# A change to a kernel

A Trainium2 kernel in Tile. Each change is traced through the code before it is run; then its result is given, and at the end why.

## The inputs

From the reference program:

~~~python
D_MODEL = 1024
BATCH = 1
SEQ = 256
DEPTH = 1
GRID_W = 64
CTX_LEN = 256
HEAD_DIM = D_MODEL // 16
A_HEADS = 4
B_HEADS = 4
C_HEADS = 8
A_WIDTH = A_HEADS * HEAD_DIM
B_WIDTH = B_HEADS * HEAD_DIM
C_WIDTH = C_HEADS * HEAD_DIM
MIX_WIDTH = A_WIDTH + B_WIDTH + C_WIDTH
HGRN_CHUNK = 16
HGRN_F_FLOOR = 1e-20
RWKV_W_RANK = 64
RWKV_A_RANK = 64
RWKV_G_RANK = 128
RWKV_LN_EPS = 64e-5
NA_WIN_ROWS = 8
NA_WIN_COLS = 16
NA_COL_BLOCK = 16
NA_KEY_COLS = NA_COL_BLOCK + NA_WIN_COLS
ROPE_THETA = 10000.0
N_GROUPS = 4
EXPERTS_PER_GROUP = 8
TOP_K_IN_GROUP = 2
D_EXPERT = 512
EPS = 1e-6
NEG_INF = -1e30
A_PROJ = 5 * A_WIDTH
B_PROJ = 3 * B_WIDTH + 2 * RWKV_W_RANK + 2 * RWKV_A_RANK + RWKV_G_RANK
C_PROJ = 3 * C_WIDTH
P_TOTAL = A_PROJ + B_PROJ + C_PROJ
kernel_name = 'hybrid_diffusion_trunk'
~~~

The reference program's inputs, by name, type and shape:

~~~text
x: float32 [1, 256, 1024]
c: float32 [1, 1024]
ctx: float32 [1, 256, 1024]
c_ctx: float32 [1024]
norm1_gain: float32 [1, 1024]
norm2_gain: float32 [1, 1024]
w_ada: float32 [1, 1024, 6144]
b_ada: float32 [1, 6144]
w_in: float32 [1, 1024, 3968]
w_out: float32 [1, 1024, 1024]
hgrn_lb_logits: float32 [2, 1, 256]
hgrn_gn_gain: float32 [1, 4, 64]
rwkv_mu: float32 [1, 1152]
rwkv_w0: float32 [1, 2, 256]
rwkv_w_up: float32 [1, 2, 64, 256]
rwkv_a0: float32 [1, 2, 256]
rwkv_a_up: float32 [1, 2, 64, 256]
rwkv_g_up: float32 [1, 128, 256]
rwkv_kk_scale: float32 [1, 256]
rwkv_k_a: float32 [1, 256]
rwkv_r_k: float32 [1, 4, 64]
rwkv_ln_gain: float32 [1, 256]
rwkv_ln_bias: float32 [1, 256]
na_q_gain: float32 [1, 64]
na_k_gain: float32 [1, 64]
na_rpb: float32 [1, 8, 15, 31]
w_router_group: float32 [1, 1024, 4]
b_router_group: float32 [1, 4]
w_router_expert: float32 [1, 1024, 32]
b_router_expert: float32 [1, 32]
w_exp_gate: float32 [1, 4, 8, 1024, 512]
w_exp_up: float32 [1, 4, 8, 1024, 512]
w_exp_down: float32 [1, 4, 8, 512, 1024]
~~~

## The kernel

This version passes the check below. Parts that the changes do not touch are left out, as marked.

~~~python
from contextlib import ExitStack
import math
import numpy as np
import concourse.bass as bass
import concourse.tile as tile
from concourse import mybir
from concourse._compat import with_exitstack
F32 = mybir.dt.float32
F32R = mybir.dt.float32r
U8 = mybir.dt.uint8
I32 = mybir.dt.int32
AF = mybir.ActivationFunctionType
ALU = mybir.AluOpType
AX = mybir.AxisListType
PSUM = bass.MemoryType.PSUM
T = 256
D = 1024
KB = 8
KAPPA = math.exp(-0.5)
HCOLS = 8192
UNIT = 512
NUNIT = 3
GR_SIZE = HCOLS + NUNIT * 2 * UNIT
RING = 3072
SCR = 1536
G_SIZE = 41472
WORK = G_SIZE - RING - SCR
ODD = 3840
PAIR = 6144
MORE = 5120
NPAIR = 16
SLOT = 64
A_Q, A_FF, A_FB, A_I, A_G = 0, 256, 512, 768, 1024
B_R, B_K, B_V, B_WD, B_AD, B_GD = 1280, 1536, 1792, 2048, 2176, 2304
C_Q, C_K, C_V = 2432, 2944, 3456
PP = {}
# ... lines 37 to 42 left out
PPW = _off
CC = {}
# ... lines 45 to 49 left out
CCW = _off
class Region:
    def __init__(self, tile_, lo, hi, ring=True):
        self.tile, self.lo, self.hi, self.at, self.ring = tile_, lo, hi, lo, ring
        self.used, self.freed, self.clock = [], {}, 0
    def gaps(self):
        edges = [self.lo] + [x for u in self.used for x in u] + [self.hi]
        return [(a, b) for a, b in zip(edges[::2], edges[1::2]) if b > a]
# ... lines 58 to 76 left out
    def fits(self, *sizes):
        kept = list(self.used)
        try:
            for n in sizes:
                a = self.find(n)
                if a is None:
                    return False
                self.used.append((a, a + n))
                self.used.sort()
            return True
        finally:
            self.used = kept
    def release(self, a, b):
        self.clock += 1
        for c in range(a // 256, (b + 255) // 256):
            self.freed[c] = self.clock
class Buf:
    def __init__(self, regions, n):
# ... lines 95 to 105 left out
        r.at = a + w
        self.ap = r.tile[:, a:a + n]
    def free(self):
        self.region.used.remove(self.key)
        self.region.release(*self.key)
ENGINES = "VSPED"
LATENCY = dict(V=0.1, S=0.1, P=0.1, E=0.1)
LOG = {}
SLACK = 4
BURST, SHARE = 4, 0.45
SETS = {AF.Sigmoid: 0, AF.Tanh: 0, AF.Exp: 1, AF.Ln: 1}
class Clock:
    TICK = 3.413
    def __init__(self):
        self.at = dict.fromkeys(ENGINES, 0.0)
        self.table = [None, 0.0, 0.0]
        self.array, self.gaps = np.zeros(4), dict(V=[], S=[], P=[])
        self.data, self.busy, self.done, self.on = {}, {}, 0.0, True
    def span(self, ap):
        w = ap.ap[0][0]
        lo = hi = ap.offset % w
        for step, n in ap.ap[1:]:
            lo, hi = lo + min(step * (n - 1), 0), hi + max(step * (n - 1), 0)
        d = self.data.get(ap.tensor.name)
        if d is None:
            d = self.data[ap.tensor.name] = np.zeros((3, w))
        return d[:, lo:hi + 1]
    def written(self, *aps):
        return max(self.span(ap)[0].max() for ap in aps)
    def cost(self, e, f, out, ins, t):
        n = 1
        for x in (ins[0] if f == "tensor_reduce" else out).shape[1:]:
            n *= x
        psum = any(x.space == PSUM for x in (out, *ins))
        small = sum(1 for x in ins if len(x.shape) == 2 and x.shape[1] == 1) if n > 1 else 0
        if e == "V":
# ... lines 142 to 153 left out
    def run(self, e, f, out, ins, func=None):
        t, o, me = self.at["E"] if e == "E" else 0.0, self.span(out), ENGINES.index(e)
        for d, w in ((o, True), *((self.span(x), False) for x in ins)):
            own = d[2] == me
            t = max(t, np.where(own, (d[0] + 0.12) * (e != "E"), d[0] + LATENCY[e]).max())
# ... lines 159 to 184 left out
    def behind(self):
        t = self.at["E"] / self.TICK
        return self.busy.get(int(t), 0) < 4200 * (t - int(t))
    def place(self, e, t, d):
        gaps = self.gaps[e]
        for n, (a, b) in enumerate(gaps):
            s = max(t, a)
            if s + d <= b:
# ... lines 193 to 198 left out
        self.at[e] = s + d
        return s, s + d
    def load(self, out, e):
        d = self.span(out)
        t = d.shape[1] * 512 / 360e3
        d[0], d[2] = max(self.at["D"] if e == "Y" else 0.0, d[:2].max() + 2.0, self.at["E"] + 2.0) + t, 4
        self.at["D"] = d[0].max() if e == "Y" else self.at["D"] + t
class Timed:
    def __init__(self, engine, name, clock):
        self.engine, self.name, self.clock = engine, name, clock
    def __getattr__(self, f):
        call = getattr(self.engine, f)
        def both(*a, **kw):
            aps = [x for x in (*a, *kw.values()) if isinstance(x, bass.AP)]
            i = call(*a, **kw)
            if not self.clock.on:
                return i
            if f == "dma_start":
                if aps[0].space != bass.MemoryType.DRAM:
                    self.clock.load(aps[0], self.name)
                return i
            LOG[getattr(i, 'ins', i).name] = (self.name, *self.clock.run(self.name, f, aps[0], aps[1:], a[2] if f == "activation" else None), f, *[(str(x.dtype), tuple(x.shape)) for x in aps[1:3]])
            return i
        return both
@with_exitstack
def trunk_kernel(ctx: ExitStack, tc: tile.TileContext, t, dbg=None, stop=None):
    nc = tc.nc
    clock = Clock()
    V, S, P, E, Y = (Timed(e, n, clock) for e, n in ((nc.vector, "V"), (nc.scalar, "S"), (nc.gpsimd, "P"), (nc.tensor, "E"),
                                                            (nc.sync, "Y")))
    dbg = dbg or (lambda *a: None)
    big = ctx.enter_context(tc.tile_pool(name="big", bufs=1))
    psp = ctx.enter_context(tc.tile_pool(name="psp", bufs=1, space=PSUM))
    G = big.tile([128, G_SIZE], F32, name="G")
    lvl = big.tile([128, 8, 128], U8, name="lvl")
    nmax = big.tile([128, 1], I32, name="nmax")
    odd = Region(G, 0, ODD, ring=False)
    work = Region(G, ODD, WORK, ring=False)
    scr = Region(G, WORK, WORK + SCR)
    ring = Region(G, WORK + SCR, G_SIZE)
    rpool_cm = tc.tile_pool(name="rpool", bufs=1)
    rpool = rpool_cm.__enter__()
    GR = rpool.tile([128, GR_SIZE], F32R, name="GR")
    rreg = Region(GR, 0, GR_SIZE)
    regions = {"piece": [ring]}
    ordered = tc.manual_schedule(engines={mybir.EngineType.PE})
    ordered.__enter__()
    more, pools = [], [work]
    def buf(n):
        return Buf(([] if n >= 128 else [odd]) + (more if work in pools else []) + pools, n)
    def obuf(n):
        return Buf([odd], n)
    def sbuf(n):
        return Buf([scr], n)
    def rbuf(n):
        return Buf([rreg], n)
    banks = {}
    state = {"next": 0, "held": 0, "limit": 0, "early": None}
    def ps(tag="rw"):
        n = {"pj": 4, "rw": 2, "hg": 2}[tag]
        p = psp.tile([128, 512], F32, name=tag, tag=tag, bufs=n)
        old = banks.setdefault(tag, [])
        if len(old) >= n:
            clock.span(p)[1] = clock.span(old[-n]).max()
        old.append(p)
        return p
    held, run = [None], [0.0, False]
    def mm(out, l, r, start=True, stop=True, **kw):
        follow(E.matmul(out, l, r, start=start, stop=stop, **kw))
    def tp(out, in_):
        follow(E.transpose(out, in_, ident))
    def follow(i):
        i = getattr(i, "ins", i)
        if dense[0]:
            while len(thin) > 1 and thin[1][0] <= now() - SLACK:
                thin.pop(0)
            if thin and thin[0][0] <= now() - SLACK:
                order(i, thin[0][1])
        else:
            thin.append((now(), i))
    thin, dense = [], [False]
    streams, flags = [], set()
    def now():
        return clock.at["E"]
    class Stream:
        def __init__(self, gen, rank, dense=False):
            self.gen, self.rank, self.dense, self.ready, self.block = gen, rank, dense, 0.0, None
            streams.append(self)
    def room(*sizes):
        return lambda: any(r.fits(*sizes) for r in pools)
    def flag(*names):
        return lambda: all(n in flags for n in names)
# ... lines 291 to 330 left out
    def in_set(which, ins):
        i = getattr(ins, "ins", ins)
        if tables["set"] != which:
            if tables["group"]:
                end = tables["group"][-1]
                for o in tables["group"][:-1]:
                    order(end, o)
                tables["last"] = end
            tables["set"], tables["group"] = which, []
        if tables["last"] is not None:
            order(i, tables["last"])
        tables["group"].append(i)
    def order(later, earlier):
        tc.add_manual_dep(later, earlier.name,
                          mybir.DependencyInfo(mybir.DependencyClass.NoSync, mybir.DependencyReason.DATA),
                          reason="function table")
    def sig(out, in_, **kw):
        in_set("sigmoid", S.activation(out, in_, AF.Sigmoid, **kw))
    def tanh(out, in_):
        in_set("sigmoid", S.activation(out, in_, AF.Tanh))
    def exp(out, in_, **kw):
        in_set("exp", S.activation(out, in_, AF.Exp, **kw))
    def ln(out, in_):
        in_set("exp", S.activation(out, in_, AF.Ln))
# ... lines 355 to 361 left out
    S.dma_start(ccb.ap, t["cc"])
    def pp(n):
        return ppb.ap[:, PP[n][0]:PP[n][1]]
    def cc(n):
        return ccb.ap[:, CC[n][0]:CC[n][1]]
    ident, ones = cc("ident"), cc("ones")
# ... lines 368 to 370 left out
    def ada_piece(k, c):
        pieces.append((("ada", k, c), [(t["w_ada"][k * 128:(k + 1) * 128, c * 1024:(c + 1) * 1024], 0)], (2, 512)))
# ... lines 373 to 400 left out
    def pump(limit=None):
        if limit is not None:
            state["limit"] = limit
        while state["next"] < len(pieces):
            key, srcs, shape = pieces[state["next"]]
            n = shape[0] * shape[1]
            if state["held"] + n > state["limit"] or all(r.find(n) is None for r in regions["piece"]):
                return
            b = Buf(regions["piece"], n)
            b.view = b.ap.rearrange("p (k c) -> p k c", k=shape[0])
            for src, o in srcs:
                dst = b.view if len(srcs) == 1 else b.view[:, :, o:o + src.shape[2]]
                Y.dma_start(b.ap if len(src.shape) == 2 else dst, src)
            b.ready = clock.at["D"]
            loaded[key] = b
            state["held"] += n
            state["next"] += 1
    def piece(key):
        return loaded[key].view
    def done(key):
        b = loaded.pop(key)
        b.free()
        state["held"] -= b.n
        pump()
    early = state["early"] = buf(4096)
    regions["piece"].append(Region(early.region.tile, early.key[0], early.key[1]))
    pump(RING + 4096)
    lvb = buf(1024)
    S.dma_start(lvb.ap, t["lvl"])
    P.tensor_copy(lvl.rearrange("p l t -> p (l t)"), lvb.ap)
    lvb.free()
    def newton_rsqrt(v, r, w):
        ln(w, v)
        exp(r, w, scale=-0.5)
        V.tensor_tensor(w, r, r, op=ALU.mult)
        V.tensor_tensor(w, w, v, op=ALU.mult)
        V.tensor_scalar(w, w, -0.5, 1.5, op0=ALU.mult, op1=ALU.add)
        V.tensor_tensor(r, r, w, op=ALU.mult)
# ... lines 439 to 442 left out
    V.memset(scb.ap, 0.0)
    cv = pp("c").rearrange("p (k m) -> p k m", k=8)
    sgc = sm[:, 16:32].rearrange("p (k m) -> p k m", k=8)
    sig(sgc, cv)
# ... lines 447 to 454 left out
    for j, src in ((0, c_tok), (1, x_tok)):
        for i in range(2):
            V.tensor_scalar(src[:, i], src[:, i], sm[:, 12 + 2 * j + i:13 + 2 * j + i], None, op0=ALU.mult)
    ada = {}
    def loaded_piece(*key):
        yield lambda: key in loaded
        yield max(0.0, loaded[key].ready - now())
    def condition(g):
        p = ps("pj")
        for k in range(KB):
            ws = []
            for h in range(2):
                key = ("ada", k, 2 * g + h)
                yield from loaded_piece(*key)
                ws.append(piece(key))
# ... lines 470 to 475 left out
        ada[g] = buf(512)
        S.dma_start(ada[g].ap, t["brow"][:, g])
        V.tensor_tensor(ada[g].ap, p, ada[g].ap, op=ALU.add)
    hTb = buf(4096)
    hT = hTb.ap.rearrange("p (k t) -> p k t", k=8)
    def turn():
        yield
        for k in range(KB):
            p = ps()
            for j, src in ((0, c_tok), (1, x_tok)):
                for i in range(2):
                    tp(p[:, j * 256 + i * 128:j * 256 + i * 128 + 128], src[:, i, k * 128:(k + 1) * 128])
            if k % 2:
                S.activation(hT[:, k], p, AF.Copy)
            else:
                V.tensor_copy(hT[:, k], p)
            yield
# ... lines 493 to 514 left out
    def low_part(k):
        (P if k % 3 == 2 else V).tensor_tensor(hl[:, k], hT[:, k], hh[:, k].bitcast(F32), op=ALU.subtract)
# ... lines 517 to 527 left out
    ALLT, LAT = slice(0, 512), slice(256, 512)
    nunit = [0]
    def project(name, outs):
        for k in range(KB):
# ... lines 532 to 547 left out
            if state["early"] is not None and not regions["piece"][-1].used:
                state["early"].free()
                state["early"] = None
    def blk(i):
        return slice(i * 128, i * 128 + 128)
    def seq(p):
        return p.rearrange("p (s c r) -> p s r c", r=4, c=64)
    def rc_(ap):
        return ap.rearrange("p (s r c) -> p s r c", r=4, c=64)
# ... lines 557 to 567 left out
    def shifted(p, m, dsts):
        n = len(dsts)
        pd = pads[npad[0] % 4]
        npad[0] += 1
        mid = pd[:, 0:n, 1:257]
        S.activation(mid.rearrange("p s (r c) -> p s r c", r=4), seq(p), AF.Copy)
        tmp = sbuf(n * 256)
        P.tensor_tensor(seg(tmp.ap), pd[:, 0:n, 0:256], pd[:, 0:n, 2:258], op=ALU.add)
        for s_, dst in enumerate(dsts):
            V.tensor_scalar(dst, pd[:, s_, 1:257], om[:, m:m + 1], None, op0=ALU.mult)
            V.scalar_tensor_tensor(dst, tmp.ap[:, s_ * 256:(s_ + 1) * 256], hm[:, m:m + 1], dst, op0=ALU.mult, op1=ALU.add)
        tmp.free()
    def runs(ap):
        return [ap[:, s_ * 256:(s_ + 1) * 256] for s_ in range(ap.shape[1] // 256)]
# ... lines 582 to 589 left out
    def quad(name, toks):
        ps_ = [ps("pj") for _ in toks]
        outs = [(p[:, 0:tk.stop - tk.start], tk, blk(i), True) for i, (p, tk) in enumerate(zip(ps_, toks))]
        yield from project(name, outs)
        return [o[0] for o in outs]
# ... lines 595 to 605 left out
        for hp in range(2):
            shifted(p4[hp], 2 + hp, runs(kc[:, hp]))
        for hp in range(2):
# ... lines 609 to 611 left out
        for hp in range(2):
# ... lines 613 to 625 left out
    def mix_rows(k0, n):
        b = buf(n * 256)
        mixb.append(b)
        for k in range(n):
            mix[k0 + k] = b.ap[:, k * 256:(k + 1) * 256]
        return b.ap.rearrange("p (k t) -> p k t", k=n)
    W = [{}, {}]
    HJ = ((0, 0), (1, 1), (0, 1), (1, 0))
    half = lambda i: slice(i * 64, i * 64 + 64)
    B4 = lambda m, n: cc(m)[:, None, :].to_broadcast([128, n, 64])
# ... lines 636 to 650 left out
    def rwkv_decays(d, hp):
        w = W[d]
        sg = w["sg", hp]
        cu, we, wi, rr = buf(512), buf(512), buf(512), buf(256)
        V.tensor_tensor_scan(cu.ap, cc("reset"), sg.ap, 0.0, ALU.mult, ALU.add)
        P.tensor_tensor(we.ap, cu.ap, sg.ap, op=ALU.subtract)
        exp(wi.ap, cu.ap, scale=KAPPA)
        exp(w["wc"][:, hp], cu.ap[:, 63::64], scale=-KAPPA)
        exp(rr.ap, cu.ap[:, 256:512], scale=-KAPPA)
        exp(we.ap, we.ap, scale=-KAPPA)
        w["dec", hp] = cu, we, wi, rr
# ... lines 662 to 664 left out
        for hp in range(2):
# ... lines 666 to 668 left out
        for hp in range(2):
# ... lines 670 to 674 left out
        V.tensor_tensor(kkb.ap, kkb.ap, lnb.ap, op=ALU.mult)
# ... lines 676 to 679 left out
        for hp in range(2):
# ... lines 681 to 696 left out
    def rwkv_chunk(d, hp):
# ... lines 698 to 700 left out
        L = Lb.ap.rearrange("p (d a s) -> p d a s", d=2, a=16)[:, d]
# ... lines 702 to 707 left out
        kt, at, qt = cu, ag, we
        V.tensor_tensor(kt.ap, kd.ap, wi.ap, op=ALU.mult)
        V.tensor_tensor(seg(ag.ap), seg(ag.ap), o(kk[:, hp]), op=ALU.mult)
        V.tensor_tensor(at.ap, ag.ap, wi.ap, op=ALU.mult)
# ... lines 712 to 731 left out
        pl = [ps("hg"), ps("hg")]
# ... lines 733 to 752 left out
        pn = [ps("hg"), ps("hg")]
# ... lines 754 to 768 left out
    def rwkv_inverse():
        L = Lb.ap.rearrange("p (a s) -> p a s", a=32)
        Bb, Xb, tb = buf(1024), buf(1024), buf(512)
        Bi = Bb.ap.rearrange("p (j i) -> p j i", j=32)
        X = Xb.ap.rearrange("p (i j) -> p i j", i=32)
# ... lines 774 to 788 left out
        Z = W[0]["Z"].ap.rearrange("p (a t) -> p a t", a=32)
        XN = XNb.ap.rearrange("p (a j) -> p a j", a=32)
        U = Ub.ap.rearrange("p (a j) -> p a j", a=32)
# ... lines 792 to 827 left out
    def rwkv_solve(d, hp):
        w = W[d]
        vtd, wc = w["vt"], w["wc"]
        Z = W[0]["Z"].ap.rearrange("p (d a t) -> p d a t", d=2, a=16)[:, d]
        A2 = w["A2"].ap.rearrange("p (g c d) -> p g c d", g=2, c=8)
        WB = w["WB"].ap.rearrange("p (g c d) -> p g c d", g=2, c=8)
        ghv = w["rh", hp].ap.rearrange("p (a c) -> p a c", a=8)
        for hf in range(2):
            p = ps("hg")
# ... lines 837 to 846 left out
        pj = [ps(), ps()]
# ... lines 848 to 861 left out
            V.tensor_tensor(A2[:, hp, 2 * f + j:7:2], pv_[:, 0, f:n], B4("eye2", n - f), op=ALU.add)
# ... lines 863 to 866 left out
    def rwkv_states(d, hp):
        w = W[d]
        wc = w["wc"]
        A2 = w["A2"].ap.rearrange("p (g c d) -> p g c d", g=2, c=8)
        WB = w["WB"].ap.rearrange("p (g c d) -> p g c d", g=2, c=8)
        for c in range(1, 7):
            p = ps("hg")
            for h in range(2):
                mm(p[half(h), 0:64], A2[half(h), hp, c], WB[half(h), hp, c - 1])
            V.scalar_tensor_tensor(WB[:, hp, c], p[:, 0:64], wc[:, hp, c:c + 1], WB[:, hp, c], op0=ALU.mult, op1=ALU.add)
            yield
    def rwkv_output(d, hp):
        w = W[d]
        vtd = w["vt"]
        WB = w["WB"].ap.rearrange("p (g c d) -> p g c d", g=2, c=8)
# ... lines 882 to 908 left out
        py = ps()
# ... lines 910 to 918 left out
    def then(gen, name):
        yield from gen
        flags.add(name)
# ... lines 922 to 927 left out
        for hp in range(2):
# ... lines 929 to 933 left out
        for hp in range(2):
            Stream(rwkv_chunk(0, hp), 0.1 + 0.1 * hp)
        yield from rwkv_values(1)
        for hp in range(2):
# ... lines 938 to 959 left out
        for hp in range(2):
# ... lines 961 to 969 left out
    def headsum(src, dst, scale, add):
        p = ps()
        mm(p, cc("bd"), src)
        V.tensor_scalar(dst, p, scale, add, op0=ALU.mult, op1=ALU.add)
    def rsqrt(ap):
        ln(ap, ap)
        exp(ap, ap, scale=-0.5)
    def to_mix(k, a, b):
        m = mix_rows(k, 2)
        for z in range(2):
            V.tensor_tensor(m[:, z].rearrange("p (c r) -> p r c", r=4), a[:, z].rearrange("p (r c) -> p r c", r=4),
                            b[:, z].rearrange("p (r c) -> p r c", r=4), op=ALU.mult)
# ... lines 982 to 985 left out
        for hp in range(2):
# ... lines 987 to 990 left out
        for hp in range(2):
# ... lines 992 to 994 left out
        V.tensor_tensor(yb.ap, yb.ap, t1.ap, op=ALU.subtract)
# ... lines 996 to 1002 left out
        V.tensor_tensor(yb.ap, yb.ap, t2.ap, op=ALU.mult)
        for hp in range(2):
            V.tensor_scalar(y[:, hp], y[:, hp], pp("lng")[:, hp:hp + 1], pp("lnb")[:, hp:hp + 1], op0=ALU.mult, op1=ALU.add)
        V.tensor_tensor(yb.ap, yb.ap, ksb.ap, op=ALU.add)
# ... lines 1007 to 1010 left out
    hg = {}
    def hgrn_project():
        def four(n):
            hg[n] = buf(1024)
            hg[n].v = hg[n].ap.rearrange("p (g t) -> p g t", g=4)
        hg["four"] = four
        one = lambda ap: ap.rearrange("p (r c) -> p r c", r=4)
# ... lines 1018 to 1028 left out
        it = [hg[n].ap.rearrange("p (i c) -> p i c", i=2) for n in ("ic", "il")]
        q = hg["q"].ap.rearrange("p (h t) -> p h t", h=2)
        tmp = [sbuf(512), sbuf(512)]
        for hp in range(2):
            S.activation(rc_(tmp[hp].ap), seq(p4[2 + hp]), AF.Copy)
        for hp in range(2):
            S.activation(rc_(q[:, hp]), seq(p4[hp]), AF.Copy)
        def turn_i():
            yield
            for hp in range(2):
                p = ps("hg")
                for i in range(4):
                    tp(p[:, blk(i)], tmp[hp].ap[:, blk(i)])
                pv_ = p.rearrange("p (s i c) -> p s i c", s=2, i=2)
                for s_ in range(2):
                    S.activation(it[s_][:, :, blk(hp)], pv_[:, s_], AF.Copy)
                tmp[hp].free()
                yield
            flags.add("it")
        Stream(turn_i(), 0.9)
    def gates_a():
        p2 = yield from quad("ga", [LAT] * 2)
        late["gab"], sgb = buf(512), buf(512)
        late["ga"] = late["gab"].ap.rearrange("p (h t) -> p h t", h=2)
        for hp in range(2):
            S.activation(rc_(late["ga"][:, hp]), seq(p2[hp]), AF.Copy)
        sig(sgb.ap, late["gab"].ap)
        P.tensor_tensor(late["gab"].ap, late["gab"].ap, sgb.ap, op=ALU.mult)
        sgb.free()
        flags.add("ga")
    def hgrn():
# ... lines 1060 to 1064 left out
        V.tensor_tensor(lbv, lbv, oml, op=ALU.mult)
        V.tensor_tensor(lbv, lbv, lbv, op=ALU.subtract)
        V.tensor_scalar(oml, lbv, -1.0, 1.0, op0=ALU.mult, op1=ALU.add)
        yield room(1024, 1024, 1024, 512)
        hg["four"]("kc")
        hg["four"]("kl")
        for a, b in (("kc", "fc"), ("kl", "fl")):
            sig(hg[a].ap, hg[b].ap, scale=-1.0)
            sig(hg[b].ap, hg[b].ap)
        for a, b in (("kc", "fc"), ("kl", "fl")):
            for g in range(4):
                V.tensor_scalar(hg[b].v[:, g], hg[b].v[:, g], oml[:, g:g + 1], lbv[:, g:g + 1], op0=ALU.mult, op1=ALU.add)
# ... lines 1077 to 1080 left out
        ex = exb.ap.rearrange("p (g t) -> p g t", g=4)
        one255 = cc("ones")[:, 0:1].to_broadcast([128, 255])
        P.memset(ex[:, 0:2, 255:256], 1.0)
        P.memset(ex[:, 2:4, 0:1], 1.0)
# ... lines 1085 to 1092 left out
        kd_ = buf(512)
        kd2 = kd_.ap.rearrange("p (h t) -> p h t", h=2)
        fl, kl = hg["fl"].v, hg["kl"].v
        P.tensor_tensor(kd2, kl[:, 0:2], kl[:, 2:4], op=ALU.add)
        yield
        yield flag("it")
        it = [hg[n].ap.rearrange("p (i c) -> p i c", i=2) for n in ("ic", "il")]
        q = hg["q"].ap.rearrange("p (h t) -> p h t", h=2)
        yield room(1024, 512, 1024, 512)
        kstb, sbdb = buf(1024), buf(512)
        kst = kstb.ap.rearrange("p (g i c) -> p g i c", g=4, i=2)
        for hf in range(2):
            p = ps("hg")
            for g in range(2):
                for i in range(2):
                    tp(p[:, (2 * g + i) * 128:(2 * g + i) * 128 + 128], ex[:, 2 * hf + g, i * 128:(i + 1) * 128])
            S.activation(kst[:, 2 * hf:2 * hf + 2], p.rearrange("p (g i c) -> p g i c", g=2, i=2), AF.Copy)
        exb.free()
        scd = buf(1024)
        SD = scd.ap.rearrange("p (r i h t) -> p r i h t", r=2, i=2, h=2)
        pp2 = [ps("hg"), ps("hg")]
        for i in range(2):
            for hp in range(2):
                for r in range(2):
                    mm(pp2[r][:, (2 * i + hp) * 128:(2 * i + hp) * 128 + 128], kd2[half(r), hp, blk(i)], q[half(r), hp, blk(i)])
        for r in range(2):
            V.tensor_tensor(SD[:, r].rearrange("p i h t -> p (i h) t"), pp2[r].rearrange("p (a t) -> p a t", a=4),
                            ident[:, None, :].to_broadcast([128, 4, 128]), op=ALU.mult)
        qpb = buf(512)
        QP, QB = qpb.ap.rearrange("p (h t) -> p h t", h=2), q
        KS, KBk = kl[:, 0:2], kl[:, 2:4]
        V.tensor_tensor(QP, q, fl[:, 0:2], op=ALU.mult)
        V.tensor_tensor(QB, q, fl[:, 2:4], op=ALU.mult)
        sbd = sbdb.ap.rearrange("p (g c) -> p g c", g=4)
        P.memset(sbdb.ap, 0.0)
        p = ps("hg")
        for g in range(4):
            for i in range(2):
                mm(p[:, g * 128:(g + 1) * 128], kst[:, g, i], it[0][:, i, (g % 2) * 128:(g % 2) * 128 + 128],
                   start=(i == 0), stop=(i == 1))
        pv_ = p.rearrange("p (g c) -> p g c", g=4)
        for h in range(2):
            S.activation(sbd[half(h), :, half(h)], pv_[half(h), :, half(h)], AF.Copy)
        kstb.free()
        kd_.free()
        hg["ic"].free()
        yield room(512, 512)
        tfb, tbb = buf(512), buf(512)
        tots = [fl[:, 0:2], fl[:, 2:4]]
        yield
        for l in range(8):
            h = 1 << l
            pp2 = [ps("hg"), ps("hg")]
            views = [x.rearrange("p (i h t) -> p i h t", i=2, h=2) for x in pp2]
            for i in range(2):
                for hp in range(2):
                    if l < 7:
                        for z, (kx, qx) in enumerate(((KS, QP), (KBk, QB))):
                            for r in range(2):
                                rhs = qx[half(r), hp, blk(i)].rearrange("p (b u h) -> p b u h", u=2, h=h)[:, :, 1 - z]
                                out_ = views[r][:, i, hp].rearrange("p (b u h) -> p b u h", u=2, h=h)[:, :, 1 - z]
                                mm(out_, kx[half(r), hp, blk(i)], rhs)
                    else:
                        kx, qx = ((KS, QP), (KBk, QB))[i]
                        for r in range(2):
                            mm(views[r][:, i, hp], kx[half(r), hp, blk(i)], qx[half(r), hp, blk(1 - i)])
            nb = 256 // (2 * h)
            for z, (kx, qx) in enumerate(((KS, QP), (KBk, QB))):
                tot = tots[z]
                qv = qx.rearrange("p g (b u h) -> p g b u h", u=2, h=h)
                kv = kx.rearrange("p g (b u h) -> p g b u h", u=2, h=h)
                tv = tot.rearrange("p g (b u) -> p g b u", u=2)
                bs = [128, 2, nb, h]
                if l < 7:
                    V.tensor_tensor(kv[:, :, :, z], kv[:, :, :, z], tv[:, :, :, 1 - z:2 - z].to_broadcast(bs), op=ALU.mult)
                V.tensor_tensor(qv[:, :, :, 1 - z], qv[:, :, :, 1 - z], tv[:, :, :, z:z + 1].to_broadcast(bs), op=ALU.mult)
                if l < 7:
                    nt = (tfb, tbb)[z].ap[:, (l % 2) * 256:(l % 2) * 256 + 2 * nb].rearrange("p (g b) -> p g b", g=2)
                    V.tensor_tensor(nt, tv[:, :, :, 0], tv[:, :, :, 1], op=ALU.mult)
                    tots[z] = nt
            for r in range(2):
                flat = pp2[r].rearrange("p (a t) -> p a t", a=4)
                if l < 7:
                    V.copy_predicated(SD[:, r].rearrange("p i h t -> p (i h) t"),
                                      lvl[:, l][:, None, :].to_broadcast([128, 4, 128]), flat)
                else:
                    S.activation(SO[:, r].rearrange("p i h t -> p (i h) t"), flat, AF.Copy)
            yield
            if l == 6:
                yield room(1024)
                sco = buf(1024)
                SO = sco.ap.rearrange("p (r i h t) -> p r i h t", r=2, i=2, h=2)
        po = ps("hg")
        for hp in range(2):
            pv_ = po[:, hp * 256:(hp + 1) * 256]
            mm(pv_, sbd[:, hp], QP[:, hp], start=True, stop=False)
            mm(pv_, sbd[:, 2 + hp], QB[:, hp], start=False, stop=False)
            for i in range(2):
                for r in range(2):
                    mm(pv_[half(r), blk(i)], it[1][:, i, half(2 * hp + r)], SD[:, r, i, hp], start=False, stop=False)
                for r in range(2):
                    mm(pv_[half(r), blk(1 - i)], it[1][:, i, half(2 * hp + r)], SO[:, r, i, hp], start=False, stop=(i == 1))
        ob, t1 = buf(512), buf(512)
        S.activation(ob.ap, po, AF.Copy)
        S.activation(t1.ap, po, AF.Square)
        for b in (tfb, tbb, scd, sco, sbdb, qpb, hg["fl"], hg["kl"], hg["il"], hg["q"]):
            b.free()
        yield
        headsum(t1.ap, t1.ap, 1.0 / 64, 1e-6)
        rsqrt(t1.ap)
        o3 = ob.ap.rearrange("p (h t) -> p h t", h=2)
        t3 = t1.ap.rearrange("p (h t) -> p h t", h=2)
        for hp in range(2):
            V.scalar_tensor_tensor(o3[:, hp], o3[:, hp], pp("gn")[:, hp:hp + 1], t3[:, hp], op0=ALU.mult, op1=ALU.mult)
        yield flag("ga")
        to_mix(0, o3, late["ga"])
# ... lines 1209 to 1213 left out
    def na_rotations():
        na["rt"] = buf(512)
        rt = na["rt"].ap.rearrange("p (w z i c) -> p w z i c", w=2, z=2, i=2)
        cos, sin = cc("cos").rearrange("p (i c) -> p i c", i=2), cc("sin").rearrange("p (i c) -> p i c", i=2)
        for w, n in ((0, "qg"), (1, "kg")):
            gn_ = pp(n)
            P.tensor_tensor(rt[:, w, 0], cos, gn_[:, None, :].to_broadcast([128, 2, 64]), op=ALU.mult)
            for z in range(2):
                P.tensor_tensor(rt[:, w, 1, :, z * 32:z * 32 + 32], sin[:, :, z * 32:z * 32 + 32],
                                gn_[:, None, (1 - z) * 32:(1 - z) * 32 + 32].to_broadcast([128, 2, 32]), op=ALU.mult)
        return rt
    def normed(xs, w, toks):
# ... lines 1226 to 1229 left out
        for z in range(n):
            sb_ = sbuf(512)
            S.activation(sb_.ap, xs[z].ap, AF.Square)
            V.tensor_reduce(ms[:, 8 * z:8 * z + 8], sb_.ap.rearrange("p (h c) -> p h c", h=8), axis=AX.X, op=ALU.add)
            sb_.free()
        V.tensor_scalar(ms, ms, 1.0 / 64, 1e-6, op0=ALU.mult, op1=ALU.add)
# ... lines 1236 to 1255 left out
            pt = ps("hg")
# ... lines 1257 to 1265 left out
            ps_ = [ps("pj") for i in toks]
# ... lines 1267 to 1294 left out
    def attend(n):
# ... lines 1296 to 1303 left out
        nb = na["nb"].ap.rearrange("p (i h k) -> p i h k", i=2, h=8)
        qT, kT, vn = na["q"], na["k"], na["v"]
        p = [ps("pj"), ps("pj")]
# ... lines 1307 to 1323 left out
        PT = [buf(512), buf(512)]
        for r in range(2):
            pt = ps("pj")
            for z, c0 in enumerate((0, 128, a)):
                tp(pt[:, blk(z)], pb_[r].ap[:, c0:c0 + 128])
            mm(pt[tail, 384:512], pb_[r].ap[:, b:b + 32], ident, tile_position=(0, tail.start))
            S.activation(PT[r].ap[:, 0:384], pt[:, 0:384], AF.Copy)
            V.tensor_copy(PT[r].ap[tail, 384:512], pt[tail, 384:512])
# ... lines 1332 to 1334 left out
        po = ps("hg")
        hs = [half(2 * g + r) for r in range(2)]
        for z, vi in enumerate((0, 1, 2 + t0)):
            for r in range(2):
                mm(po[half(r), 0:128], vn[vi][:, hs[r]], PT[r].ap[:, blk(z)], start=(z == 0), stop=False)
        for r in range(2):
            mm(po[half(r), 0:128], vn[2 + tt_][tail, hs[r]], PT[r].ap[tail, 384:512], start=False, stop=True,
               tile_position=(tail.start, r * 64))
        V.tensor_copy(mix[4 + g][:, tq], po[:, 0:128])
        for r in range(2):
            PT[r].free()
        flags.add(("values", n))
    def attention():
        yield flag("proj", ("normed", 0), ("normed", 1))
        yield
        for n in range(8):
            Stream(attend(n), 2.0 + 0.01 * n)
        yield flag(*[("values", n) for n in range(8)])
        for b in (na["qb"], *na["kb"], *na["vb"], na["nb"], na["rt"]):
            b.free()
    def close_projections():
        rpool_cm.__exit__(None, None, None)
        gpool = ctx.enter_context(tc.tile_pool(name="gpool", bufs=1))
        G2 = gpool.tile([128, GR_SIZE], F32, name="G2")
        more.append(Region(G2, 0, MORE, ring=False))
        regions["piece"] = [ring, Region(G2, MORE, GR_SIZE)]
        pump(RING + GR_SIZE - MORE)
    mod = [None] * 4
    modb = [None] * 4
    def spread(g):
        for n in (2 * g - 2, 2 * g - 1):
            yield room(1024, 1024)
            modb[n] = buf(1024)
            mod[n] = modb[n].ap
            for hf in range(2):
                c = 2 * (n % 2) + hf
                r_ = slice(32 * c, 32 * c + 32)
                p = ps("pj")
                mm(p, cc("sel")[r_], ada[g].ap[r_], tile_position=(32 * c, 0))
                S.activation(mod[n][:, hf * 512:(hf + 1) * 512], p, AF.Copy)
                yield 0.0
        ada[g].free()
    def project_out():
        nonlocal xb, x_tok
        yield room(2048, 1024)
        xb = buf(2048)
        x_tok = xb.ap.rearrange("p (i d) -> p i d", i=2)
        n2b = buf(1024)
        S.dma_start(n2b.ap, t["n2"].to_broadcast([128, 1024]))
        V.scalar_tensor_tensor(mod[2], mod[2], 1.0, n2b.ap, op0=ALU.add, op1=ALU.mult)
        n2b.free()
        S.dma_start(x_tok, t["x"].rearrange("(i p) d -> p i d", p=128))
        yield flag("hgrn")
        yield from out_blocks((0, 1), range(2))
        for i in range(2):
            yield flag(*[("values", 4 * i + g) for g in range(4)])
            yield from out_blocks((4, 5, 6, 7), (i,))
        yield flag("rwkv")
        yield from out_blocks((2, 3), range(2))
    def out_blocks(ks, tiles):
# ... lines 1395 to 1397 left out
        for i in tiles:
            for hf in range(2):
                hs = slice(hf * 512, hf * 512 + 512)
                p = ps("pj")
                for k in ks:
                    mm(p, mix[k][:, i * 128:(i + 1) * 128], piece(("wo", k))[:, 0, hs], start=(k == ks[0]), stop=(k == ks[-1]))
                tmp = sbuf(512)
                V.tensor_tensor(tmp.ap, p, mod[0][:, hs], op=ALU.mult)
                (V if last else P).tensor_tensor(x_tok[:, i, hs], x_tok[:, i, hs], tmp.ap, op=ALU.add)
                tmp.free()
# ... lines 1408 to 1431 left out
    def prefetch():
        yield flag("rwkv", "mods")
        late["h2b"], late["yab"] = buf(2048), buf(2048)
        pools.remove(work)
        hand_over(PAIR)
# ... lines 1437 to 1450 left out
    plog = ps("hg")
# ... lines 1452 to 1463 left out
        for hf in range(2):
# ... lines 1465 to 1478 left out
    def rt_(n):
        a = rtb.ap[:, ro[0]:ro[0] + 2 * n].rearrange("p (i c) -> p i c", i=2)
        ro[0] += 2 * n
        return a
# ... lines 1483 to 1486 left out
    def first_max(x, n, oh):
        m, eq, mi = rt_(1), rt_(n), rt_(1)
        V.tensor_reduce(m, x, axis=AX.X, op=ALU.max)
        V.tensor_tensor(eq, x, m.to_broadcast([128, 2, n]), op=ALU.is_equal)
        V.scalar_tensor_tensor(eq, eq, -64.0, io[:, None, 0:n].to_broadcast([128, 2, n]), op0=ALU.mult, op1=ALU.add)
        V.tensor_reduce(mi, eq, axis=AX.X, op=ALU.min)
        V.tensor_tensor(oh, eq, mi.to_broadcast([128, 2, n]), op=ALU.is_equal)
        return m
# ... lines 1495 to 1498 left out
    V.tensor_tensor(ge, gl, gm.to_broadcast([128, 2, 4]), op=ALU.subtract)
    exp(ge, ge)
    V.tensor_reduce(gw, ge, axis=AX.X, op=ALU.add)
# ... lines 1502 to 1513 left out
    V.tensor_tensor(e2, m2, m1, op=ALU.subtract)
    exp(e2, e2)
    V.tensor_scalar(w1, e2, 1.0, None, op0=ALU.add)
    V.reciprocal(w1, w1)
    V.tensor_tensor(w1, w1, gw, op=ALU.mult)
    V.tensor_tensor(w2, e2, w1, op=ALU.mult)
    s8 = rt_(8)
    V.tensor_tensor(s8, oh1, oh2, op=ALU.add)
    V.tensor_tensor(oh1, oh1, w1.to_broadcast([128, 2, 8]), op=ALU.mult)
    V.tensor_tensor(oh2, oh2, w2.to_broadcast([128, 2, 8]), op=ALU.mult)
    V.tensor_tensor(oh1, oh1, oh2, op=ALU.add)
    comb, selm, rk = rt_(32), rt_(32), rt_(32)
    V.tensor_tensor(v4(comb), be(oh1), bg(ohg), op=ALU.mult)
    V.tensor_tensor(v4(selm), be(s8), bg(ohg), op=ALU.mult)
# ... lines 1528 to 1552 left out
        for half in range(2):
# ... lines 1554 to 1571 left out
            pg[m] = ps("pj")
# ... lines 1573 to 1591 left out
        for half in range(2):
# ... lines 1593 to 1603 left out
        for hf in range(2):
# ... lines 1605 to 1616 left out
    clock.on = False
# ... lines 1618 to 1647 left out
                pg = [ps("pj"), ps("pj")]
# ... lines 1649 to 1674 left out
        for hf in range(2):
# ... lines 1676 to 1679 left out
def _pack(inputs):
    f = {k: np.asarray(v) for k, v in inputs.items()}
    pp = np.zeros((128, PPW), np.float32)
    def put(n, a):
        pp[:, PP[n][0]:PP[n][1]] = a.reshape(128, -1)
    def chan(a, nb):
        return a.reshape(nb, 128).T
    put("n1", chan(f["norm1_gain"][0], 8))
# ... lines 1688 to 1703 left out
    put("kg", np.repeat(f["na_k_gain"][0][None], 128, 0))
    put("wup", f["rwkv_w_up"][0].reshape(128, 256))
    put("aup", f["rwkv_a_up"][0].reshape(128, 256))
    put("gup", f["rwkv_g_up"][0])
    brow = np.zeros((128, 3, 512), np.float32)
    ba = f["b_ada"][0].reshape(3, 4, 512)
    for c in range(4):
        for v in range(2):
            brow[32 * c + v] = ba[:, c]
    cc = np.zeros((128, CCW), np.float32)
    def cput(n, a):
        cc[:, CC[n][0]:CC[n][1]] = a.reshape(128, -1)
    i128 = np.arange(128)
    cput("ident", np.eye(128, dtype=np.float32))
    cput("bd", (i128[:, None] // 64 == i128[None] // 64).astype(np.float32))
    cput("ones", np.ones((128, 128), np.float32))
    s64, t64 = (i128 % 64)[:, None], np.arange(64)[None]
    cput("lo", (t64 < s64).astype(np.float32))
    cput("up", (t64 > s64).astype(np.float32))
    cput("upi", (t64 >= s64).astype(np.float32))
    cput("nupi", -(t64 >= s64).astype(np.float32))
    cput("reset", np.repeat((np.arange(512) % 64 != 0).astype(np.float32)[None], 128, 0))
    cput("eye2", (t64 == s64).astype(np.float32))
    inv = 10000.0 ** (-np.arange(16, dtype=np.float32) / 16)
    tp = np.arange(256)
    pr, pc = (tp % 4).astype(np.float32), (tp // 4).astype(np.float32)
    ang = np.concatenate([pr[:, None] * inv, pc[:, None] * inv], axis=1).astype(np.float32)
    cos, sin = np.cos(ang), np.sin(ang)
    cosf = np.concatenate([cos, cos], axis=1).reshape(2, 128, 64).transpose(1, 0, 2)
    sinf = np.concatenate([-sin, sin], axis=1).reshape(2, 128, 64).transpose(1, 0, 2)
    cput("cos", np.ascontiguousarray(cosf).astype(np.float32))
    cput("sin", np.ascontiguousarray(sinf).astype(np.float32))
    cput("before", (i128[:, None] < i128[None]).astype(np.float32))
    cput("iota", np.repeat(np.arange(64, dtype=np.float32)[None], 128, 0))
    sel = np.repeat((i128 % 32 == 0).astype(np.float32)[:, None], 128, 1)
    cput("sel", sel)
    lv = np.zeros((128, 8, 128), np.float32)
    for l in range(7):
        lv[:, l] = ((i128[:, None] >> l) ^ 1) == (i128[None] >> l)
    lv[:, 7] = np.eye(128)
    order = (tp % 4) * 64 + tp // 4
    rpb = f["na_rpb"][0]
    nb = np.empty((128, 2, 8, 160), np.float32)
    for i in range(2):
        tq = np.arange(128) + 128 * i
        tk = np.arange(160) + 96 * i
        qc, qr, kc, kr = tq // 4, tq % 4, tk // 4, tk % 4
        ws = np.clip(qc - 8, 0, 48)
        win = (kc[None] >= ws[:, None]) & (kc[None] < ws[:, None] + 16)
        ri = kr[None] - qr[:, None] + 7
        ci = np.clip(kc[None] - qc[:, None] + 15, 0, 30)
        nb[:, i] = np.where(win[:, None], rpb[:, ri, ci].transpose(1, 0, 2), np.float32(-1e30))
    return {
        "pp": pp, "cc": cc, "brow": brow, "lvl": lv.reshape(128, 1024), "nabias": nb.reshape(128, 2560),
        "x": f["x"][0][order], "ctx": f["ctx"][0][order], "w_ada": f["w_ada"][0], "w_in": f["w_in"][0], "w_out": f["w_out"][0],
        "n2": f["norm2_gain"],
        "wg": f["w_exp_gate"][0].reshape(32, 1024, 512), "wu": f["w_exp_up"][0].reshape(32, 1024, 512),
        "wd": f["w_exp_down"][0].reshape(32, 512, 1024),
    }
def kernel(**inputs):
    import concourse.bacc as _bacc
    import concourse.tile as _tile
    from concourse.bass_utils import run_bass_kernel_spmd as _run
    nc = _bacc.Bacc("TRN2", target_bir_lowering=False, num_devices=1)
    arrays, aps = {}, {}
    for name, a in _pack(inputs).items():
        a = np.ascontiguousarray(a)
        arrays[f"in_{name}_dram"] = a
        aps[name] = nc.dram_tensor(f"in_{name}_dram", a.shape, mybir.dt.from_np(a.dtype), kind="ExternalInput").ap()
    aps["out"] = nc.dram_tensor("out_0_dram", (256, 1024), F32, kind="ExternalOutput").ap()
    with _tile.TileContext(nc, schedule_with_timeline_sim=True) as tc:
        trunk_kernel(tc, aps)
    r = _run(nc, [arrays], core_ids=[0])
    return np.ascontiguousarray(r.results[0]["out_0_dram"].reshape(64, 4, 1024).transpose(1, 0, 2)).reshape(1, 256, 1024)
~~~

## The check

Each version is built for the chip and then run in the instruction-level simulator with its race detector on. The run must end, and the outputs must be finite and agree with the reference within bounds. A version can fail by a data race, a semaphore race, a deadlock, NaN or inf, wrong values, a read of memory that it has not written, or a refusal by the build. The simulator fills memory that was never written with NaN and refuses most reads of bytes that still belong to an earlier tile. Tile gives a tile its slot at its first write; tiles of one tag take their slots in the order in which the code first writes them, while other ready work may be reordered; a deadlock over slots is found when the kernel is built.

## Change 1, to the kernel above

~~~diff
--- before.py
+++ after.py
@@ -112,7 +112,7 @@
 LATENCY = dict(V=0.1, S=0.1, P=0.1, E=0.1)
 LOG = {}
 SLACK = 4
-BURST, SHARE = 4, 0.45
+BURST, SHARE = 8.0, 0.45
 SETS = {AF.Sigmoid: 0, AF.Tanh: 0, AF.Exp: 1, AF.Ln: 1}
 class Clock:
     TICK = 3.413
@@ -230,7 +230,7 @@
     big = ctx.enter_context(tc.tile_pool(name="big", bufs=1))
     psp = ctx.enter_context(tc.tile_pool(name="psp", bufs=1, space=PSUM))
     G = big.tile([128, G_SIZE], F32, name="G")
-    lvl = big.tile([128, 8, 128], U8, name="lvl")
+    lvl = big.tile([128, 6, 64], U8, name="lvl")
     nmax = big.tile([128, 1], I32, name="nmax")
     odd = Region(G, 0, ODD, ring=False)
     work = Region(G, ODD, WORK, ring=False)
@@ -241,7 +241,7 @@
     GR = rpool.tile([128, GR_SIZE], F32R, name="GR")
     rreg = Region(GR, 0, GR_SIZE)
     regions = {"piece": [ring]}
-    ordered = tc.manual_schedule(engines={mybir.EngineType.PE})
+    ordered = tc.manual_schedule(engines={mybir.EngineType.SP})
     ordered.__enter__()
     more, pools = [], [work]
     def buf(n):
@@ -425,7 +425,7 @@
     early = state["early"] = buf(4096)
     regions["piece"].append(Region(early.region.tile, early.key[0], early.key[1]))
     pump(RING + 4096)
-    lvb = buf(1024)
+    lvb = buf(384)
     S.dma_start(lvb.ap, t["lvl"])
     P.tensor_copy(lvl.rearrange("p l t -> p (l t)"), lvb.ap)
     lvb.free()
@@ -1108,16 +1108,17 @@
                     tp(p[:, (2 * g + i) * 128:(2 * g + i) * 128 + 128], ex[:, 2 * hf + g, i * 128:(i + 1) * 128])
             S.activation(kst[:, 2 * hf:2 * hf + 2], p.rearrange("p (g i c) -> p g i c", g=2, i=2), AF.Copy)
         exb.free()
-        scd = buf(1024)
-        SD = scd.ap.rearrange("p (r i h t) -> p r i h t", r=2, i=2, h=2)
+        scd = [buf(512), buf(512)]
+        SD, SB = (b.ap.rearrange("p (r a t) -> p r a t", r=2, a=4) for b in scd)
+        sub = lambda i, b: slice(i * 128 + b * 64, i * 128 + b * 64 + 64)
         pp2 = [ps("hg"), ps("hg")]
-        for i in range(2):
-            for hp in range(2):
+        for a in range(4):
+            i, hp = divmod(a, 2)
+            for b in range(2):
                 for r in range(2):
-                    mm(pp2[r][:, (2 * i + hp) * 128:(2 * i + hp) * 128 + 128], kd2[half(r), hp, blk(i)], q[half(r), hp, blk(i)])
+                    mm(pp2[r][half(b), a * 64:a * 64 + 64], kd2[half(r), hp, sub(i, b)], q[half(r), hp, sub(i, b)])
         for r in range(2):
-            V.tensor_tensor(SD[:, r].rearrange("p i h t -> p (i h) t"), pp2[r].rearrange("p (a t) -> p a t", a=4),
-                            ident[:, None, :].to_broadcast([128, 4, 128]), op=ALU.mult)
+            V.tensor_tensor(SD[:, r], pp2[r][:, 0:256].rearrange("p (a t) -> p a t", a=4), B4("eye2", 4), op=ALU.mult)
         qpb = buf(512)
         QP, QB = qpb.ap.rearrange("p (h t) -> p h t", h=2), q
         KS, KBk = kl[:, 0:2], kl[:, 2:4]
@@ -1143,19 +1144,19 @@
         for l in range(8):
             h = 1 << l
             pp2 = [ps("hg"), ps("hg")]
-            views = [x.rearrange("p (i h t) -> p i h t", i=2, h=2) for x in pp2]
-            for i in range(2):
-                for hp in range(2):
-                    if l < 7:
-                        for z, (kx, qx) in enumerate(((KS, QP), (KBk, QB))):
-                            for r in range(2):
-                                rhs = qx[half(r), hp, blk(i)].rearrange("p (b u h) -> p b u h", u=2, h=h)[:, :, 1 - z]
-                                out_ = views[r][:, i, hp].rearrange("p (b u h) -> p b u h", u=2, h=h)[:, :, 1 - z]
-                                mm(out_, kx[half(r), hp, blk(i)], rhs)
-                    else:
-                        kx, qx = ((KS, QP), (KBk, QB))[i]
-                        for r in range(2):
-                            mm(views[r][:, i, hp], kx[half(r), hp, blk(i)], qx[half(r), hp, blk(1 - i)])
+            for a in range(4):
+                i, hp = divmod(a, 2)
+                for z, (kx, qx) in enumerate(((KS, QP), (KBk, QB))):
+                    for r in range(2):
+                        if l < 6:
+                            two = lambda x: x.rearrange("p (b u h) -> p b u h", u=2, h=h)[:, :, 1 - z]
+                            for b in range(2):
+                                mm(two(pp2[r][half(b), a * 64:a * 64 + 64]), kx[half(r), hp, sub(i, b)],
+                                   two(qx[half(r), hp, sub(i, b)]))
+                        elif l == 6:
+                            mm(pp2[r][half(z), a * 64:a * 64 + 64], kx[half(r), hp, sub(i, z)], qx[half(r), hp, sub(i, 1 - z)])
+                        elif z == i:
+                            mm(pp2[r][:, blk(a)], kx[half(r), hp, blk(i)], qx[half(r), hp, blk(1 - i)])
             nb = 256 // (2 * h)
             for z, (kx, qx) in enumerate(((KS, QP), (KBk, QB))):
                 tot = tots[z]
@@ -1171,31 +1172,33 @@
                     V.tensor_tensor(nt, tv[:, :, :, 0], tv[:, :, :, 1], op=ALU.mult)
                     tots[z] = nt
             for r in range(2):
-                flat = pp2[r].rearrange("p (a t) -> p a t", a=4)
-                if l < 7:
-                    V.copy_predicated(SD[:, r].rearrange("p i h t -> p (i h) t"),
-                                      lvl[:, l][:, None, :].to_broadcast([128, 4, 128]), flat)
+                flat = pp2[r][:, 0:512 if l == 7 else 256].rearrange("p (a t) -> p a t", a=4)
+                if l < 6:
+                    V.copy_predicated(SD[:, r], lvl[:, l][:, None, :].to_broadcast([128, 4, 64]), flat)
                 else:
-                    S.activation(SO[:, r].rearrange("p i h t -> p (i h) t"), flat, AF.Copy)
+                    S.activation((SB if l == 6 else SO)[:, r], flat, AF.Copy)
             yield
             if l == 6:
                 yield room(1024)
                 sco = buf(1024)
-                SO = sco.ap.rearrange("p (r i h t) -> p r i h t", r=2, i=2, h=2)
+                SO = sco.ap.rearrange("p (r a t) -> p r a t", r=2, a=4)
         po = ps("hg")
         for hp in range(2):
             pv_ = po[:, hp * 256:(hp + 1) * 256]
             mm(pv_, sbd[:, hp], QP[:, hp], start=True, stop=False)
             mm(pv_, sbd[:, 2 + hp], QB[:, hp], start=False, stop=False)
             for i in range(2):
+                vi = lambda b, r: it[1][half(b), i, half(2 * hp + r)]
+                for x in range(2):
+                    for b in range(2):
+                        for r in range(2):
+                            mm(pv_[half(r), sub(i, b ^ x)], vi(b, r), (SD, SB)[x][half(b), r, 2 * i + hp], start=False, stop=False)
                 for r in range(2):
-                    mm(pv_[half(r), blk(i)], it[1][:, i, half(2 * hp + r)], SD[:, r, i, hp], start=False, stop=False)
-                for r in range(2):
-                    mm(pv_[half(r), blk(1 - i)], it[1][:, i, half(2 * hp + r)], SO[:, r, i, hp], start=False, stop=(i == 1))
+                    mm(pv_[half(r), blk(1 - i)], it[1][:, i, half(2 * hp + r)], SO[:, r, 2 * i + hp], start=False, stop=(i == 1))
         ob, t1 = buf(512), buf(512)
         S.activation(ob.ap, po, AF.Copy)
         S.activation(t1.ap, po, AF.Square)
-        for b in (tfb, tbb, scd, sco, sbdb, qpb, hg["fl"], hg["kl"], hg["il"], hg["q"]):
+        for b in (tfb, tbb, *scd, sco, sbdb, qpb, hg["fl"], hg["kl"], hg["il"], hg["q"]):
             b.free()
         yield
         headsum(t1.ap, t1.ap, 1.0 / 64, 1e-6)
@@ -1737,10 +1740,7 @@
     cput("iota", np.repeat(np.arange(64, dtype=np.float32)[None], 128, 0))
     sel = np.repeat((i128 % 32 == 0).astype(np.float32)[:, None], 128, 1)
     cput("sel", sel)
-    lv = np.zeros((128, 8, 128), np.float32)
-    for l in range(7):
-        lv[:, l] = ((i128[:, None] >> l) ^ 1) == (i128[None] >> l)
-    lv[:, 7] = np.eye(128)
+    lv = np.stack([((s64 >> l) ^ 1) == (t64 >> l) for l in range(6)], axis=1).astype(np.float32)
     order = (tp % 4) * 64 + tp // 4
     rpb = f["na_rpb"][0]
     nb = np.empty((128, 2, 8, 160), np.float32)
@@ -1754,7 +1754,7 @@
         ci = np.clip(kc[None] - qc[:, None] + 15, 0, 30)
         nb[:, i] = np.where(win[:, None], rpb[:, ri, ci].transpose(1, 0, 2), np.float32(-1e30))
     return {
-        "pp": pp, "cc": cc, "brow": brow, "lvl": lv.reshape(128, 1024), "nabias": nb.reshape(128, 2560),
+        "pp": pp, "cc": cc, "brow": brow, "lvl": lv.reshape(128, 384), "nabias": nb.reshape(128, 2560),
         "x": f["x"][0][order], "ctx": f["ctx"][0][order], "w_ada": f["w_ada"][0], "w_in": f["w_in"][0], "w_out": f["w_out"][0],
         "n2": f["norm2_gain"],
         "wg": f["w_exp_gate"][0].reshape(32, 1024, 512), "wu": f["w_exp_up"][0].reshape(32, 1024, 512),
~~~

### Trace

1. The hunks, in order.
- `BURST` goes from 4 to 8.0; its reader is not printed.
- `lvl` shrinks to [128, 6, 64] U8; `lvb` to 384 columns.
- `manual_schedule` moves from the PE queue to the SP queue.
- `scd` becomes two buffers of 512: `SD` and `SB`, each [128, r=2, a=4, t=64]. The diagonal scores become 64×64 matmuls into `pp2[r][half(b), a*64:a*64+64]`, tag "hg", 2 slots.
- The level loop splits into l<6, l==6 and l==7, with new evacuations.
- The output matmuls of `SD` into `po` become 64-row pieces `vi(b, r)` on partitions `half(b)`.
- `_pack` builds `lv` as [128, 6, 64], sent as (128, 384).

2. Sizes of `lvl`. 6×64 = 384 equals `buf(384)` and the reshape. `s64` is [128,1] and `t64` is [1,64], so each mask is [128,64], and the stack on axis 1 gives [128,6,64]. `lvl[:, l]` is read only for l<6. Space shrinks: `scd` stays at 1024 columns in all.

3. Diagonal. For a=0, b=0: `kd2[half(r), 0, 0:64]` against `q[half(r), 0, 0:64]`, into partitions 0-63, columns 0-63. For a=3, b=1: tokens 192:256, partitions 64-127, columns 192-255. Over a and b all 128 partitions × columns 0:256 are written, and the reader takes `pp2[r][:, 0:256]`. `eye2` is `t64 == s64`, the identity in each partition half. Does one bank see two row tiles? The operands start at `half(r)` and the bank is `pp2[r]`, so each bank has one row tile; b selects only the column tile. This writes all of `SD` before any `copy_predicated`.

4. Levels below 6. For l=0, h=1: `two` views 64 columns as (32, 2, 1); z=0 writes the odd columns with `KS`, `QP`, and z=1 the even ones with `KBk`, `QB`. For l=5, h=32: z=0 writes columns 32:64, z=1 columns 0:32. Both z together fill the block, so `flat` over 0:256 is fully written. Every matmul has start=True, which clears bits and leaves data, and nothing accumulates here. The mask pairs keys and queries whose `>> l` values differ in the last bit; for l≤5 such pairs lie in one 64-token block, so nothing is lost by dropping the cross blocks.

5. Level 6. z=0 puts keys `sub(i,0)` on partitions 0-63 with queries `sub(i,1)`, forward, keys earlier than queries. z=1 puts keys `sub(i,1)` on partitions 64-127 with queries `sub(i,0)`, backward. So `SB[half(b), r, a]` holds keys of block b against queries of block 1-b. The old mask for l=6 kept exactly these two quarters. `S.activation` writes all of `SB[:, r]` from columns 0:256, which both z filled.

6. Level 7. `z == i` picks (KS, QP) for i=0 and (KBk, QB) for i=1, into `blk(a)`, a = 2i+hp, columns 0:512. `SO` is [128, 2, 4, 128] and is allocated after l==6. The reader `SO[:, r, 2*i+hp]` matches the writer's index.

7. Output indices. x=0 takes `SD[half(b)]` to queries `sub(i, b)`; x=1 takes `SB[half(b)]` to `sub(i, b^1)`, as step 5 laid it out. `vi(b, r)` is [64 tokens, 64 channels] on partitions `half(b)`, the same start as the moving operand. The arithmetic agrees with the old form.

8. Row tiles in the output bank. `po = ps("hg")` is one tile of 512 fp32, one bank. For hp=0, i=0, x=0 the code issues:
- b=0, r=0: operands at partition 0, output partitions 0-63, columns 0:64.
- b=0, r=1: operands at 0, output 64-127, columns 0:64.
- b=1, r=0: operands at 64, output 0-63, columns 64:128.
- b=1, r=1: operands at 64, output 64-127, columns 64:128.
Then x=1 returns to row 0, output 0-63, columns 64:128, the columns that row 64 has just written. The first and third matmuls are different row tiles of the 64×64 tiling, and both write quadrants 0-1 of one bank. The same pattern recurs up to hp=1, i=1, columns 384:512. The old code contracted all 128 partitions here, so it had no such pair.

9. Does anything separate them? The Trainium skill, page "TensorE: Matmul & The Clock Gate", states that matmuls start and end in program order, but that matmuls on different row groups run concurrently, a few nanoseconds apart. The Trainium skill, page "PSUM — Partial Sum Buffer", states that different row tiles may not use one bank at once, that software must synchronise them, and that such writes raise the collision error from 4 fp32 columns up; these write 64. Tile gives two TensorE writes queue order only. `follow` adds only `NoSync` edges through `order`. No printed line puts a wait between b=0 and b=1. This is a PSUM bank conflict.

10. Can reordering remove it? All sixteen pairs of pieces target the one tile `po`, and each output block receives one write from row 0 and one from row 64. Some row-0 write is followed by a row-64 write in the same quadrants on any order, unless unrelated work happens to fall between; that would be timing, not synchronisation.

11. Accumulation bits in `po`. For hp=0, `mm(pv_, sbd[:, 0], QP[:, 0], start=True)` clears the bank's bits on four quadrants and sets columns 0:256; later matmuls add. For hp=1 the start clears the whole bank again, including the bits of columns 0:256. With PE in program order that came after hp=0 finished. With PE no longer manually ordered, could the hp=1 start move ahead of hp=0's last adds? The columns are disjoint, and whether the scheduler orders them is not decided by printed lines. If it moved, on a chip later hp=0 matmuls would overwrite and values would be wrong. This is possible only.

12. Schedule and `BURST`. With SP in program order, the weight loads in `pump` wait on freed regions in the order written; every dependency points backward in the written order, so SP order alone forms no cycle. The "hg" tag has 2 slots, and `pp2` holds both until its evacuations, which need no third slot. How `run_streams` interleaves streams under `BURST` = 8.0, and whether it needs an integer, is left out.

13. Weighing. Shapes, masks, coverage and indices close in steps 2 to 7. The conflict of steps 8 to 10 follows from printed lines and is closed by none; it ranks first. The bit-clearing hazard of step 11 and a slot deadlock from the new interleaving depend on unseen scheduling and rank below. The forecast is a PSUM bank conflict between row tiles 0 and 64 writing `po`, reported either by the race detector or already as a refusal by the build.

Verdict before the run: it fails with a data race (chance of passing: 27 in 100).

### Result

The version failed with a data race.

~~~text
PsumBankConflict: PSUM bank conflict (core 0): PE WRITE(hg_1084) and the earlier PE WRITE(hg_1084) both use PSUM bank 7, partitions 0-31, and nothing orders them: the earlier instruction is PE instruction #618 and engine PE is only synchronized with PE instructions through #607. PSUM collision: two Tensor Engine matmuls from different row tiles (stationary operands at SBUF partitions 0 and 64, tiling mode 64x64) write the same PSUM bank quadrant (partitions 0-63 and 0-63) without ordering. The PE array runs different row tiles of one tiling mode concurrently; on trn2 this is NRT error 1004 (PSUM_COLLISION) at 4 or more fp32 columns per matmul and silently wrong sums at 1-2 columns.
Prior Instruction I-1087 :  PE Matmult out=[dt.float32@hg_1084_set:[[512, 64], [1, 64]]] in=[dt.float32@G_61_set+12032:[[41472, 64], [1, 64]], dt.float32@G_61_set+33024:[[41472, 64], [1, 64]]] start_tensor_calc=False stop_tensor_calc=False tile_size=(64, 64) tile_position=(0, 0) 
Current Instruction I-1089 :  PE Matmult out=[dt.float32@hg_1084_set+64:[[512, 64], [1, 64]]] in=[dt.float32@G_61_set+2666240:[[41472, 64], [1, 64]], dt.float32@G_61_set+2687232:[[41472, 64], [1, 64]]] start_tensor_calc=False stop_tensor_calc=False tile_size=(64, 64) tile_position=(64, 0) 
~~~

## Trying a fix

Steps 8 to 10 found this. I-1087 and I-1089 are `vi(0, 0)` and `vi(1, 0)`, row tiles 0 and 64, at columns 0 and 64 of `po` (`hg_1084`, bank 7). The repair must give each row tile its own bank and add the sums afterwards.

~~~diff
--- before.py
+++ after.py
@@ -1183,9 +1183,9 @@
                 sco = buf(1024)
                 SO = sco.ap.rearrange("p (r a t) -> p r a t", r=2, a=4)
-        po = ps("hg")
+        po = [ps("hg"), ps("hg")]
         for hp in range(2):
-            pv_ = po[:, hp * 256:(hp + 1) * 256]
-            mm(pv_, sbd[:, hp], QP[:, hp], start=True, stop=False)
-            mm(pv_, sbd[:, 2 + hp], QB[:, hp], start=False, stop=False)
+            pv_ = [x[:, hp * 256:(hp + 1) * 256] for x in po]
+            mm(pv_[0], sbd[:, hp], QP[:, hp], start=True, stop=False)
+            mm(pv_[1], sbd[:, 2 + hp], QB[:, hp], start=True, stop=False)
             for i in range(2):
                 vi = lambda b, r: it[1][half(b), i, half(2 * hp + r)]
@@ -1193,10 +1193,12 @@
                     for b in range(2):
                         for r in range(2):
-                            mm(pv_[half(r), sub(i, b ^ x)], vi(b, r), (SD, SB)[x][half(b), r, 2 * i + hp], start=False, stop=False)
+                            mm(pv_[b][half(r), sub(i, b ^ x)], vi(b, r), (SD, SB)[x][half(b), r, 2 * i + hp],
+                               start=False, stop=(i == x == b == 1))
                 for r in range(2):
-                    mm(pv_[half(r), blk(1 - i)], it[1][:, i, half(2 * hp + r)], SO[:, r, 2 * i + hp], start=False, stop=(i == 1))
+                    mm(pv_[0][half(r), blk(1 - i)], it[1][:, i, half(2 * hp + r)], SO[:, r, 2 * i + hp], start=False, stop=(i == 1))
         ob, t1 = buf(512), buf(512)
-        S.activation(ob.ap, po, AF.Copy)
-        S.activation(t1.ap, po, AF.Square)
+        S.activation(ob.ap, po[0], AF.Copy)
+        V.tensor_tensor(ob.ap, po[1], ob.ap, op=ALU.add)
+        S.activation(t1.ap, ob.ap, AF.Square)
         for b in (tfb, tbb, *scd, sco, sbdb, qpb, hg["fl"], hg["kl"], hg["il"], hg["q"]):
             b.free()
~~~

Row tile 0 now writes only `po[0]` and row tile 64 only `po[1]`; each bank gets a full-height start over all its columns. The two tiles fit the two "hg" slots, as `pp2` did, and the add reads one PSUM operand. Risks are the return from 64-row to 128-row matmuls in `po[0]`, which the failed run never reached, and the `hp=1` start moving early because PE is no longer manually ordered. Both seem less likely than a pass. Chance of passing: 77 in 100.

The patched version passed the check.

The run confirms that `po[0]` and `po[1]` remove the conflict and that the return to 128-row matmuls is accepted; the patched version was not run on a chip. The patch cures the fault and keeps the 64-token blocks. It gives up a spare "hg" slot there, and `Square` now waits for an added VectorE add. The cause's "must give each row tile its own bank" is too strong: a wait between the row tiles would also do.

## Why change 1 failed

The deciding rule is in the message and in the Trainium skill, page "PSUM — Partial Sum Buffer": different row tiles of one tiling mode may not write one bank quadrant unsynchronized, even at disjoint columns. At these widths a trn2 would raise error 1004 (not run).

Before the change each of these matmuls contracted all 128 partitions, so `po` saw no second row tile. The level loop keeps its 64-row matmuls safely, since row tile r writes only `pp2[r]`.

The trace in hindsight. Steps 8 and 9 decided it, and both hold: step 8 named the pair and step 9 gave the rule. Step 10's "on any order" goes further than the ground it gives: on paper alone, an order with all the row-64 writes first would not fit it. A row-0 write would then follow them into the same quadrants, and queue order alone would still not separate the two row tiles. The result settles the doubt at the end of step 13: the build accepted the kernel and the detector reported the conflict.

Step 11's second fault rested on unseen scheduling. The patched version keeps the SP schedule and a `start=True` matmul for each `hp` in each of its two banks, and its values were correct in the simulator, which follows the written-bits. So no start took effect too early in that build, which does not settle how the build of change 1 alone was ordered. Step 12 rested on left-out code that interleaves the streams, and the name `run_streams` that it gives is not in the printed lines; `BURST` = 8.0 built, and neither version's result reports a deadlock.

To carry over. When a change splits a 128-row contraction into 64-row matmuls, list for each the start partition of its operands and the bank and quadrants of its output. Two row starts of one tiling mode on one bank quadrant need a wait or an explicit drain, or separate PSUM tiles; disjoint columns do not separate them.
